# A change to a kernel

A Trainium2 kernel in raw Bass. Each change is traced through the code before it is run; then its result is given, and at the end why.

## The inputs

From the reference program:

~~~python
D_MODEL = 1024
BATCH = 1
SEQ = 1024
DEPTH = 2
NUM_MIXERS = 3
HEAD_DIM = 128
D_INNER = 2 * D_MODEL
MEM_HEADS = 4
MEM_LEN = 256
MIX_HEADS = D_INNER // HEAD_DIM - MEM_HEADS
A_KV_HEADS = MIX_HEADS // 3
A_GROUP = MIX_HEADS // A_KV_HEADS
A_WINDOW = 128
B_GROUPS = ((128, 1), (512, 4), (2048, 16))
NA_ROWS = 8
NA_COLS = 16
GRID_W = 64
ROPE_THETA = 500000.0
ROPE_DIMS = HEAD_DIM // 4
LN_EPS = 1e-5
ALPHA = (2 * DEPTH) ** 0.25
BETA = (8 * DEPTH) ** -0.25
NEG_INF = -1e30
N_A = len(range(0, DEPTH, NUM_MIXERS))
N_B = len(range(1, DEPTH, NUM_MIXERS))
N_C = len(range(2, DEPTH, NUM_MIXERS))
SPLIT_A = (MIX_HEADS * HEAD_DIM, A_KV_HEADS * HEAD_DIM, A_KV_HEADS * HEAD_DIM, MEM_HEADS * HEAD_DIM, D_INNER)
SPLIT_B = (len(B_GROUPS) * MIX_HEADS * HEAD_DIM, MIX_HEADS * HEAD_DIM, MIX_HEADS * HEAD_DIM, MEM_HEADS * HEAD_DIM, D_INNER)
SPLIT_C = (MIX_HEADS * HEAD_DIM, MIX_HEADS * HEAD_DIM, MIX_HEADS * HEAD_DIM, MEM_HEADS * HEAD_DIM, D_INNER)
def setup_inputs(seed: int = 0) -> dict:
    key = jax.random.key(seed)
    ks = jax.random.split(key, 12)
    nrm = jax.random.normal
    f32 = jnp.float32
    x = nrm(ks[0], (BATCH, SEQ, D_MODEL), f32)
    mem = nrm(ks[1], (BATCH, MEM_LEN, D_MODEL), f32)
    w_in_a = nrm(ks[2], (N_A, D_MODEL, sum(SPLIT_A)), f32) * D_MODEL ** -0.5
    sink_a = nrm(ks[3], (N_A, MIX_HEADS), f32)
    w_in_b = nrm(ks[4], (N_B, D_MODEL, sum(SPLIT_B)), f32) * D_MODEL ** -0.5
    w_in_c = nrm(ks[5], (N_C, D_MODEL, sum(SPLIT_C)), f32) * D_MODEL ** -0.5
    rpb_c = nrm(ks[6], (N_C, MIX_HEADS, 2 * NA_ROWS - 1, 2 * NA_COLS - 1), f32) * 0.1
    w_mkv = nrm(ks[7], (DEPTH, D_MODEL, 2 * MEM_HEADS * HEAD_DIM), f32) * D_MODEL ** -0.5
    w_out = nrm(ks[8], (DEPTH, D_INNER, D_MODEL), f32) * (D_INNER ** -0.5 * BETA)
    ln_g = 1.0 + 0.05 * nrm(ks[9], (DEPTH, D_MODEL), f32)
    ln_b = 0.02 * nrm(ks[10], (DEPTH, D_MODEL), f32)
    return {"x": x, "mem": mem, "w_in_a": w_in_a, "sink_a": sink_a, "w_in_b": w_in_b,
            "w_in_c": w_in_c, "rpb_c": rpb_c, "w_mkv": w_mkv, "w_out": w_out,
            "ln_g": ln_g, "ln_b": ln_b}
def setup_inputs(seed=0):
    import zlib
    import numpy as np
    out = dict(_drawn_inputs(seed))
    spreads = {}
    factors = {'mem': 3.847, 'sink_a': 8.0, 'w_mkv': 3.595}
    for name, (base, spread) in spreads.items():
        noise = np.random.default_rng([zlib.crc32(name.encode()), seed]).standard_normal(out[name].shape)
        drawn = base * np.exp(spread * noise) if base else spread * noise
        out[name] = __import__('jax').numpy.asarray(drawn.astype(out[name].dtype))
    for name, factor in factors.items():
        out[name] = (out[name] * factor).astype(out[name].dtype)
    return out
~~~

## The kernel

This version passes the check below. Parts that the changes do not touch are left out, as marked.

~~~python
from contextlib import ExitStack
import numpy as np
import concourse.bass as bass
from concourse import mybir
F32 = mybir.dt.float32
F32R = mybir.dt.float32r
ALU = mybir.AluOpType
ACT = mybir.ActivationFunctionType
P = 128
D = 1024
L = 1024
MEM = 256
DH = 128
HEADS = 12
# ... lines 15 to 27 left out
TILES = L // P
# ... lines 29 to 42 left out
STEPS = 4 * PRODUCTS
PAIRS = (20, 40)
FIRST_PAIR = (0, 20)
# ... lines 46 to 73 left out
def stage_of(g, j):
    layer = layer_of(g)
    return LAYER_STAGE[layer] + PRODUCTS * (g - FIRST_PAIR[layer]) + j
def load_of(g, m):
    layer = layer_of(g)
    return LAYER_LOAD[layer] + 4 * (g - FIRST_PAIR[layer]) + m
def last_stage(load):
    if load < MKV_STAGES:
        return load
    for layer in range(DEPTH):
        if load < OUT_LOAD[layer]:
            g, m = divmod(load - LAYER_LOAD[layer], 4)
            return stage_of(g + FIRST_PAIR[layer], (4, 6, 4, 5)[m])
# ... lines 87 to 91 left out
class Dest:
    def __init__(self, buf, kind, rot=0, order=1):
        self.buf, self.kind, self.rot, self.order = buf, kind, rot, order
        self.rope = kind in ("k", "q")
        self.factor = -SCALE if kind in ("q", "m") else 1.0
    def pieces(self, h):
        first = h * HALF
        if self.order > 1 or first >= self.rot:
            return [(first - self.rot, first, HALF)]
        return [(0, self.rot, HALF - self.rot), (L - self.rot, 0, self.rot)]
    def views(self, h, parts=P):
        buf = self.buf[0:parts, :]
        if self.order > 1:
            d, n = self.order, HALF // self.order
            return [(buf.rearrange("p (r n) -> p r n", r=d)[:, :, h * n:(h + 1) * n],
# ... lines 107 to 109 left out
        return [(buf[:, at:at + n], taker(t - h * HALF, n)) for at, t, n in self.pieces(h)]
class Pair:
    def __init__(self, g, first, second, columns):
        self.g, self.dests, self.columns = g, (first, second), columns
        self.ropes = []
        gates = [e for e in range(2) if self.dests[e].kind == "g"]
# ... lines 116 to 121 left out
class Job:
    def __init__(self, start, tiles, order, values, out, group=0, sink=None, whole=True, stat=0,
                 needs=(), rows=None, gap=2):
        self.gap = gap
        self.start, self.tiles, self.order, self.values, self.out = start, tiles, order, values, out
        self.group, self.sink, self.whole, self.stat = group, sink, whole, stat
        self.needs, self.rows = dict(needs), rows
        self.number = 0
        halves = [t // 4 for t in order]
# ... lines 131 to 137 left out
def encoder(nc, x, mem, w_in_a, sink_a, w_in_b, w_mkv, w_out, ln_g, ln_b,
            rope_cos, rope_sin, mask_a, mask_b, mask_w, mask_b2, identity, out):
    ctx = ExitStack()
    with ctx:
# ... lines 142 to 175 left out
        work = sb("work", [P, WORDS])
# ... lines 177 to 200 left out
        b_q = [at(14336, L), at(0, L), at(1024, L)]
# ... lines 202 to 206 left out
        b_o = [None, at(11264, L), at(12288, L)]
# ... lines 208 to 238 left out
        r5_done = sem("r5_done")
        r2_done = sem("r2_done")
        c12_done = sem("c12_done")
        c22_done = sem("c22_done")
# ... lines 243 to 269 left out
        s_ready = sem("s_ready")
        s_free = sem("s_free")
# ... lines 272 to 330 left out
        for i in range(HEADS):
            add_pair(w_in_b[0], b_col(0, i), Dest(b_q[0], "q", rot=W_B),
                     b_col(1, i), Dest(b_q[1], "q", rot=4 * W_B))
            pairs[-1].ropes = later + [(1, 1, 57), (1, 0, 61)]
            add_pair(w_in_b[0], B_K + i * DH, Dest(b_k, "k", order=4), B_V + i * DH, Dest(b_v, "v"))
            pairs[-1].ropes = soon
            q = Dest(b_q[2], "q", order=16)
# ... lines 338 to 342 left out
        mq_b = [b_vbuf[0], b_q[0], b_q[1], b_k]
        add_pair(w_in_b[0], B_MQ + DH, Dest(mq_b[1], "m"), B_MQ + 2 * DH, Dest(mq_b[2], "m"))
        add_pair(w_in_b[0], B_MQ + 3 * DH, Dest(mq_b[3], "m"), B_G + (HEADS - 1) * DH, gate_b)
        mg_b = [b_q[2], b_k16, b_vbuf[2], b_gate]
# ... lines 347 to 350 left out
        def step_at(layer, pair, s):
            return STEPS * pair + s
        def pair_at(layer, T, offset):
# ... lines 354 to 356 left out
            return pairs[FIRST_PAIR[layer] + n]
# ... lines 358 to 361 left out
        for layer in range(DEPTH):
            for g in range(FIRST_PAIR[layer], FIRST_PAIR[layer] + PAIRS[layer]):
                T0 = step_at(layer, g - FIRST_PAIR[layer], 0)
# ... lines 365 to 374 left out
        def ready(g, e, h):
            if pairs[g].dests[e].rope:
                return rope_done, rope_no[g, e, h] + 1
            return landed(g, e, h)
        def a_tiles(q, k):
            tiles = []
            for t in range(TILES):
                lo, hi = max(t - 1, 0), min(t + 2, TILES)
                m0 = (lo - t + 1) * P
                tiles.append((q[:, t * P:(t + 1) * P], k[:, lo * P:hi * P], (hi - lo) * P,
                              m_a[:, m0:m0 + (hi - lo) * P],
                              [(b, (b - lo) * P) for b in range(lo, hi)]))
            return tiles
        def mem_tiles(q, k, zero):
            return [(q[:, t * P:(t + 1) * P], k, MEM, zero, [(0, 0), (1, P)])
                    for t in range(TILES)]
        def b_tiles(g):
            q, tiles = b_q[g], []
            kd = b_k.rearrange("p (r n) -> p r n", r=4)
            if g == 0:
                for t in range(TILES - 1):
                    tiles.append((q[:, t * P:(t + 1) * P], kd[:, :, 32 * t:32 * t + 64], 2 * P, m_b,
                                  [(t, 0), (t + 1, P)]))
                ends = b_k.rearrange("p (r t n) -> p r t n", r=4, t=TILES)[:, :, 0:TILES:TILES - 1, :]
                tiles.append((q[:, L - P:L], ends, 2 * P, m_w, [(0, 0), (TILES - 1, P)]))
            elif g == 1:
                qd = dilated(q, 4)
                for r in range(4):
                    for e, m in enumerate((m_b, m_w)):
                        tiles.append((qd[:, r, e * P:(e + 1) * P], kd[:, r, :], 2 * P, m,
                                      [(2 * r, 0), (2 * r + 1, P)]))
            else:
                for t in range(TILES):
                    cols = slice(t * P, (t + 1) * P)
                    tiles.append((q[:, cols], b_k16[:, cols], P, m_b2, [(t, 0)]))
            return tiles
        def chunks_of(v):
            return lambda c: v[:, c * P:(c + 1) * P]
        jobs, outcomes, fills = ([], []), ([], []), ({}, {})
        stores, store_done = {name: 0 for name in stored}, {}
        def add_job(layer, pair, s, **kw):
            job = Job(step_at(layer, pair, s), **kw)
            jobs[layer].append(job)
            return job
        def add_outcome(layer, number, o, gate, gate_pair, e, t1, t0, t_store, name, head=None):
            stores[name] += 1
            store_done[layer, number] = stored[name], 16 * stores[name]
            outcomes[layer].append((number, o, gate, gate_pair, e, {1: t1, 0: t0}, t_store, name,
                                    head))
        def free(name):
            return [(stored[name], 16 * stores[name])] if stores[name] else []
        A_ORDER = (5, 6, 7, 4, 3, 2, 1, 0)
        MEM_ORDER = (4, 5, 6, 7, 0, 1, 2, 3)
        for u in range(KV):
            for j in range(GROUP):
                h, gk, gq = u * GROUP + j, 4 * u, 4 * u + 1 + j
                job = add_job(0, 4 * u + 2 + j, 2, tiles=a_tiles(a_q[h % 2], a_k[u % 2]),
                              order=A_ORDER, values=chunks_of(a_vbuf), out=a_o[j], sink=h,
                              stat=h % 3, gap=3,
                              needs={0: [ready(gk, 0, 0), ready(gq, 0, 1)], 4: [ready(gq, 0, 0)]})
                job.free = free(f"o{j}")
                gp = 4 * u + (2, 3, 5)[j] if h < HEADS - 1 else 4 * KV
                T0 = step_at(0, gp, 0)
                add_outcome(0, h, a_o[j], a_gate, gp, 1, T0 + 35, T0 + 36, T0 + 37, f"o{j}")
            first = step_at(0, 4 * u + 2, 0)
            here = [(c22_done, 4 * u + 1), (c21_done, 4 * u + 1)]
            tiles_v = [a_v[:, t * P:(t + 1) * P] for t in range(TILES)]
            fills[0][first] = (here, tiles_v[0:4], a_vbuf, 0)
            fills[0][first + 1] = (here, tiles_v[4:8], a_vbuf, HALF)
        for i, (pair, s) in enumerate(((17, 2), (17, 18), (18, 6), (19, 2))):
            gq = (1, 16, 17, 18)[i]
            e = 1 if i == 0 else 0
            kv, name = a_kv[i % 2], f"o{i % 3}"
            job = add_job(0, pair, s, tiles=mem_tiles(mq_a[i], kv[:, 0:MEM], m_0), order=MEM_ORDER,
                          values=chunks_of(kv[:, MEM:2 * MEM]), out=a_o[i % 3], stat=3,
                          needs={0: [ready(gq, e, 1), (mem_kv_in[i], 16)], 4: [ready(gq, e, 0)]})
            job.free = free(name)
            T0 = step_at(0, (17, 18, 19, 19)[i], 0)
            t1, t0 = (T0 + 31, T0 + 32) if i != 2 else (T0 + 26, T0 + 28)
            add_outcome(0, HEADS + i, a_o[i % 3], a_k[0] if i == 2 else a_gate,
                        (17, 18, 19, 19)[i], 0 if i == 2 else 1, t1, t0, max(t0, t1) + 1, name)
        stores_after = [dict(stores)]
        F = FIRST_PAIR[1]
        for i in range(HEADS):
            pa, pb, pc = F + 3 * i, F + 3 * i + 1, F + 3 * i + 2
            parity = i % 2
            name = "o0" if parity == 0 else "o3"
            after = [(mixed, 10 * i)] if i else []
            job = add_job(1, 3 * i + 2, 2, tiles=b_tiles(0), order=(4, 5, 6, 3, 2, 1, 0, 7),
                          values=chunks_of(b_vbuf[0]), out=b_o0[parity], group=0, whole=False,
# ... lines 465 to 473 stand in the diff
                          values=chunks_of(b_vbuf[2]), rows=(rows_16_in, 32 * (i + 1)),
                          out=b_o[2], group=2, whole=False, stat=2,
                          gap=3 if i < HEADS - 1 else 2,
                          needs={0: [ready(pc, 0, 0), (k16_done, i + 1)]})
            job.free = after
            T0 = step_at(1, 3 * i + 5, 0)
            gp = (F + 3 * i + 5, 1) if i < HEADS - 1 else (F + 37, 1)
            add_outcome(1, i, b_o0[parity], b_gate, gp[0], gp[1], T0 + 44, T0 + 34, T0 + 45, name, i)
            T0 = step_at(1, 3 * i + 2, 0)
            tiles_v = [b_v[:, t * P:(t + 1) * P] for t in range(TILES)]
            fills[1][T0 + 3] = ([(c22_done, pb + 1)], tiles_v[4:8], b_vbuf[0], HALF)
            fills[1][T0 + 4] = ([(c21_done, pb + 1)], tiles_v[0:4], b_vbuf[0], 0)
        kv_b = [b_v[:, 0:HALF], b_vbuf[1][:, 0:HALF], b_vbuf[1][:, HALF:], turned]
        o_b = [(b_o0[0], "o0"), (b_vbuf[0], "vb0"), (b_q[0], "q0"), (b_o0[0], "o0")]
        for i, (pair, s) in enumerate(((37, 18), (38, 6), (38, 22), (39, 10))):
            gq, e = ((None, 0), (F + 36, 0), (F + 36, 1), (F + 37, 0))[i]
            kv, (o, name) = kv_b[i], o_b[i]
            needs = {0: [(mem_kv_in[i], 32)]}
            if i == 0:
                needs[0].append((mq_in, 16))
            else:
                needs[0].append(ready(gq, e, 1))
                needs[4] = [ready(gq, e, 0)]
            job = add_job(1, pair, s, tiles=mem_tiles(mq_b[i], kv[:, 0:MEM], m_b), order=MEM_ORDER,
                          values=chunks_of(kv[:, MEM:2 * MEM]), out=o, stat=3, needs=needs)
            job.free = free(name)
            T0 = step_at(1, (38, 38, 39, 39)[i], 0)
            t1, t0 = ((T0 + 28, T0 + 29), (T0 + 32, T0 + 36), (T0 + 28, T0 + 29),
                      (T0 + 33, T0 + 35))[i]
            add_outcome(1, HEADS + i, o, mg_b[i], F + (38, 38, 39, 39)[i], (0, 1, 0, 1)[i], t1, t0,
                        t0 + 1, name)
        stores_after.append(dict(stores))
        tile_no, x_no, y_no, job_no = {}, {}, {}, 0
        def stat_time(i):
            return step_at(1, 3 * i + 4, 27 if i < HEADS - 1 else 22)
        stats_at = {stat_time(i): i for i in range(HEADS)}
        y_at = ({}, {})
        for layer in range(DEPTH):
            for number, o, gate, gp, e, times, t_store, name, head in outcomes[layer]:
                for h in range(2):
                    assert times[h] not in y_at[layer]
                    y_at[layer][times[h]] = (number, h)
        x_total = 0
        def tile_at(layer, T, lag):
            for job in jobs[layer]:
                n, odd = divmod(T - lag - job.start, job.gap)
                if not odd and 0 <= n < TILES:
                    return job, n
            return None
        for layer in range(DEPTH):
            for job in jobs[layer]:
                job.number, job_no = job_no, job_no + 1
            for T in steps(layer):
                if T in fills[layer]:
                    x_no[layer, T, "fill"], x_total = x_total, x_total + 1
                due = tile_at(layer, T, LAG_T)
                if due is not None:
                    x_no[layer, T, "tile"], x_total = x_total, x_total + 1
                if layer == 1 and T in stats_at:
                    x_no[layer, T, "stat"], x_total = x_total, x_total + 1
                if T in y_at[layer]:
                    y_no[(layer,) + y_at[layer][T]] = len(y_no)
        def tile_count(job, n):
            return job.number * TILES + n
        def norm_count(job, n):
            earlier = 3 * HEADS if job.number > HEADS + MEM_HEADS else 0
            return tile_count(job, n) - earlier * TILES
        def soft_rows_of(i):
            return (r5 if i < HEADS - 1 else turned)[0:3 * TILES, 0:2 * P].rearrange(
                "p (a n) -> p a n", a=2)
        def turned_views(dest, h):
            b = turned[0:ROPE, :]
            if dest.order > 1:
                return [(b.rearrange("p (r n) -> p r n", r=dest.order), dest.views(h, ROPE)[0][1])]
            return [(take(b), take) for _, take in dest.views(h, ROPE)]
        def y_ready(layer, number):
            return max(y_no[layer, number, h] for h in range(2)) + 1
        def x_of_tile(layer, job, n):
            return x_no[layer, job.start + job.gap * n + LAG_T, "tile"]
        def products(layer):
            return STEPS * PAIRS[layer]
        def s_view(layer, b, n, sink=False):
# ... lines 556 to 558 left out
        def p_view(layer, b, n, sink=False):
# ... lines 560 to 563 left out
        def source(n):
            for layer in range(DEPTH):
                j = n - LAYER_STAGE[layer]
                if 0 <= j < PRODUCTS * PAIRS[layer]:
                    g, j = FIRST_PAIR[layer] + j // PRODUCTS, j % PRODUCTS
# ... lines 569 to 582 left out
        def pair_product(n):
            for layer in range(DEPTH):
                j = n - LAYER_STAGE[layer]
                if 0 <= j < PRODUCTS * PAIRS[layer]:
                    return FIRST_PAIR[layer] + j // PRODUCTS, j % PRODUCTS
# ... lines 588 to 647 left out
        def is_late(n):
            piece = out_piece(n)
            return piece is not None and piece[2] in LATE
# ... lines 651 to 673 left out
        def _(sp):
# ... lines 675 to 681 left out
            def weight_piece(load):
# ... lines 683 to 686 left out
                for layer in range(DEPTH):
                    if load < OUT_LOAD[layer]:
                        n, m = divmod(load - LAYER_LOAD[layer], 4)
                        w, c0, c1 = pairs[FIRST_PAIR[layer] + n].columns
# ... lines 691 to 734 left out
            def memory_a(T):
# ... lines 736 to 740 left out
                for i, when in ((0, step_at(0, 17, 26)), (1, step_at(0, 18, 14))):
                    if T == when:
                        sp.wait_ge(pv_done, tile_count(jobs[0][HEADS + i], TILES - 1) + 1)
# ... lines 744 to 761 left out
            def values(T):
                for i in range(HEADS):
# ... lines 764 to 771 left out
                    if T == step_at(1, 3 * i + 2, 14):
                        sp.wait_ge(values_out, 16 * (i + 1))
                        if i > 0:
                            sp.wait_ge(pv_done, tile_count(jobs[1][3 * i - 1], TILES - 1) + 1)
# ... lines 776 to 783 left out
            def exchange(T):
                for i in range(HEADS):
                    s = T - step_at(1, 3 * i + 5, 0)
                    if s == 0:
                        stat = x_no[1, stat_time(i), "stat"]
                        sp.wait_ge(t_free, stat + 1)
# ... lines 790 to 804 left out
                    if s == 18:
# ... lines 806 to 808 left out
                        else:
                            sp.wait_ge(pv_done, tile_count(jobs[1][3 * HEADS], TILES - 1) + 1)
# ... lines 811 to 817 left out
            def memory_b(T):
                if T == step_at(1, 3, 2):
                    sp.wait_ge(c22_done, FIRST_PAIR[1] + 3)
                    sp.wait_ge(c21_done, FIRST_PAIR[1] + 3)
                    nc.sync.dma_start(mq_dram, b_gate).then_inc(spilled, 16)
                if T == step_at(1, 37, 4):
                    sp.wait_ge(pv_done, tile_count(jobs[1][3 * HEADS - 3], TILES - 1) + 1)
# ... lines 825 to 830 left out
                if T == step_at(1, 37, 2):
                    sp.wait_ge(pv_done, tile_count(jobs[1][3 * HEADS - 2], TILES - 1) + 1)
# ... lines 833 to 836 left out
            def run(layer):
                for T in steps(layer):
# ... lines 839 to 845 left out
                    if T == products(layer) - 11:
                        sp.wait_ge(*product_done(FIRST_PAIR[layer] + PAIRS[layer] - 1, 1))
# ... lines 848 to 909 left out
        def _(pool):
# ... lines 911 to 913 left out
            def run(layer):
                for T in steps(layer):
                    if layer == 1:
                        if T == step_at(1, 37, 0):
                            pool.wait_ge(s_free, tile_count(jobs[1][3 * HEADS - 2], TILES - 1) + 1)
# ... lines 919 to 930 left out
        def _(pe):
# ... lines 932 to 960 left out
            def product_begins(g, j):
                layer = layer_of(g)
                first = g == FIRST_PAIR[layer]
# ... lines 964 to 995 left out
            def scores(layer, job, n):
                q, k, size, _, _ = job.tiles[job.order[n]]
                for s, value in job.needs.get(n, ()):
                    pe.wait_ge(s, value)
                count = tile_count(job, n)
                if count >= 2:
                    pe.wait_ge(s_free, count - 1)
                nc.tensor.matmul(SB[count % 2][:, 0:size], q, k, start=True, stop=True
                                 ).then_inc(s_ready, 1)
            def transposes(layer, job, n):
                x_n, count = x_of_tile(layer, job, n), tile_count(job, n)
                size, chunks = job.tiles[job.order[n]][2], job.tiles[job.order[n]][4]
                p = p_view(layer, count % 3, size)
                if job.whole:
# ... lines 1010 to 1018 left out
            def outputs(layer, job, n):
                t, count = job.order[n], tile_count(job, n)
                if n == 0 and job.number > 0:
                    pe.wait_ge(o_free, 2 * job.number)
                if n == 0 and job.rows is not None:
# ... lines 1024 to 1026 left out
                chunks = job.tiles[t][4]
# ... lines 1028 to 1031 left out
            def statistics(T):
                x_n = x_no[1, T, "stat"]
                pe.wait_ge(exp_done, tile_count(jobs[1][3 * stats_at[T] + 2], TILES - 1) + 1)
# ... lines 1035 to 1040 left out
            def run(layer):
                for T in steps(layer):
                    if T < products(layer):
                        g, s = FIRST_PAIR[layer] + T // STEPS, T % STEPS
# ... lines 1045 to 1060 left out
                    if due is not None:
                        outputs(layer, *due)
                    due = tile_at(layer, T, LAG_T)
                    if due is not None:
# ... lines 1065 to 1068 left out
                    if due is not None:
# ... lines 1070 to 1097 left out
            def out_projection(layer):
                g = FIRST_PAIR[layer] + PAIRS[layer] - 1
                tiles = 8 * (jobs[layer][-1].number + 1)
                transposed = max(n for key, n in x_no.items() if key[0] == layer) + 1
                freed = {0: (c21_done, c11_done)[(g + 0) % 2], 1: (c21_done, c11_done)[(g + 1) % 2]}
                copied_out = [(s_free, tiles), (s_free, tiles), (freed[0], g + 1),
                              (t_free, transposed), (t_free, transposed),
                              (o_free, 2 * (jobs[layer][-1].number + 1)),
                              (o_free, 2 * (jobs[layer][-1].number + 1)), (freed[1], g + 1)]
# ... lines 1107 to 1159 left out
        def _(act):
            def split_hi(n):
# ... lines 1162 to 1164 left out
                if before is not None:
# ... lines 1166 to 1209 left out
            def first_part(g, h, j, done):
                dest = pairs[g].dests[0]
# ... lines 1212 to 1214 left out
                if h == 0 and g == FIRST_PAIR[1]:
# ... lines 1216 to 1221 left out
            def fifth_part(layer, g):
                if g > FIRST_PAIR[layer]:
# ... lines 1224 to 1227 left out
                exchanged = sum(1 for i in range(HEADS - 1) if FIRST_PAIR[1] + 3 * i + 5 <= g)
# ... lines 1229 to 1231 left out
                evicted(r5, PB[1 - g % 2][:, :], pairs[g].dests[1].factor).then_inc(r5_done, 1)
            def last_part(g):
                dest = pairs[g].dests[1]
                if g == FIRST_PAIR[1]:
# ... lines 1236 to 1245 left out
            def transposed(layer, job, n):
                x_n, count = x_of_tile(layer, job, n), tile_count(job, n)
                cols = len(job.tiles[job.order[n]][4]) * P
# ... lines 1249 to 1251 left out
            def statistics(T):
                i, x_n = stats_at[T], x_no[1, T, "stat"]
                if i < HEADS - 1:
                    act.wait_ge(c22_done, FIRST_PAIR[1] + 3 * i + 5)
# ... lines 1256 to 1260 left out
            def exponential(layer, job, n):
                t, count = job.order[n], tile_count(job, n)
                size, sink = job.tiles[t][2], job.sink is not None
                act.wait_ge(s_free, count + 1)
                nc.scalar.activation(p_view(layer, count % 3, size, sink),
                                     s_view(layer, count % 3, size, sink), ACT.Exp,
                                     bias=low[:, job.stat, t:t + 1], scale=-1.0,
                                     accum_out=zsum[:, job.stat, t:t + 1]).then_inc(exp_done, 1)
            def placed(job, h):
                b, o = OB[job.bank(h)], job.out
                if job.whole:
                    return [(b[:, :], o[:, h * HALF:(h + 1) * HALF])]
                if job.group == 2:
                    return [(b[:, :].rearrange("p (r n) -> p r n", r=TILES),
                             dilated(o, 16)[:, h * TILES:(h + 1) * TILES, :])]
                if job.group == 1:
# ... lines 1277 to 1284 left out
            def output_half(job, n):
# ... lines 1286 to 1288 left out
                act.wait_ge(pv_done, tile_count(job, n) + 1)
# ... lines 1290 to 1292 left out
            def keys_in_runs(i):
                act.wait_ge(*ready(FIRST_PAIR[1] + 3 * i + 1, 0, 0))
# ... lines 1295 to 1297 left out
            def squashed(key):
# ... lines 1299 to 1303 left out
                nc.scalar.activation(r5, pairs[g].dests[e].buf[:, h * HALF:(h + 1) * HALF], ACT.Tanh,
# ... lines 1305 to 1308 left out
            def y_tile(layer, q):
                slot, (h, e) = q % Y_RAW, Y_ORDER[q]
                act.wait_ge(y_full[slot], 16 * ((layer * 2 * NE + q) // Y_RAW + 1))
                if q == 0:
                    act.wait_ge(*product_done(FIRST_PAIR[layer] + PAIRS[layer] - 1, 2))
# ... lines 1314 to 1320 left out
            def run(layer):
                for T in steps(layer):
                    pair = pair_at(layer, T, 4)
                    if pair is not None:
                        first_part(pair.g, 0, 0, r1_done)
                    pair = pair_at(layer, T, 8)
                    if pair is not None:
                        fifth_part(layer, pair.g)
                    pair = pair_at(layer, T, 12)
                    if pair is not None:
                        first_part(pair.g, 1, 2, r2_done)
                    pair = pair_at(layer, T, STEPS)
                    if pair is not None:
                        last_part(pair.g)
# ... lines 1335 to 1338 left out
                    if due is not None:
# ... lines 1340 to 1343 left out
                    if due is not None:
# ... lines 1345 to 1348 left out
                    if due is not None and due[1] in due[0].done:
# ... lines 1350 to 1408 left out
        def _(dve):
# ... lines 1410 to 1412 left out
            def split_lo(n):
# ... lines 1414 to 1418 left out
                if due is not None and due[1] == 0 and due[0] in FIRST_PAIR:
                    first_sum(due[0])
                if due is not None and due[1] == 1:
# ... lines 1422 to 1498 left out
            def summed(g, e, h, j, bank_, before, done):
                dest = pairs[g].dests[e]
# ... lines 1501 to 1508 left out
            def turn(key):
                g, e, h = key
                dest = pairs[g].dests[e]
# ... lines 1512 to 1517 left out
            def by_cosine(key):
                g, e, h = key
                dve.wait_ge(rope_turned, rope_no[key] + 1)
                for view, take in pairs[g].dests[e].views(h, ROPE):
                    two(view, view, take(cosb[:, h * HALF:(h + 1) * HALF]), ALU.mult)
            def by_sine(key):
                g, e, h = key
                for b, take in turned_views(pairs[g].dests[e], h):
                    mul = two(b, b, take(sinb[:, h * HALF:(h + 1) * HALF]), ALU.mult)
                mul.then_inc(rope_mul, 1)
            def turn_ends(key):
                g, e, h = key
                dest = pairs[g].dests[e]
# ... lines 1531 to 1534 left out
            def gated(key):
                g, e, h = key
                half = pairs[g].dests[e].buf[:, h * HALF:(h + 1) * HALF]
# ... lines 1538 to 1545 left out
            def mask(layer, job, n):
                t, count = job.order[n], tile_count(job, n)
                size, m = job.tiles[t][2:4]
                dve.wait_ge(s_ready, count + 1)
                if layer == 1 and job.whole:
                    dve.wait_ge(zeroed, 1)
                start = 3.0e38 if job.sink is None else sinks_neg[:, job.sink:job.sink + 1]
                s, raw_s = s_view(layer, count % 3, size), SB[count % 2][:, 0:size]
                if layer == 1 and job.group == 0 and not job.whole:
                    raw_s = raw_s.rearrange("p (r n) -> p n r", r=4)
                    s, m = (v.rearrange("p (n r) -> p n r", r=4) for v in (s, m))
                nc.vector.tensor_tensor_reduce(s, raw_s, m, 1.0, start, ALU.add, ALU.min,
                                               low[:, job.stat, t:t + 1]).then_inc(s_free, 1)
            def normalise(layer, job, n):
                t, count, m = job.order[n], tile_count(job, n), norm_count(job, n)
                dve.wait_ge(exp_done, count + 1)
                nc.vector.reciprocal(zinv[:, job.stat, t:t + 1], zsum[:, job.stat, t:t + 1]
                                     ).then_inc(zinv_done, 1)
                p = p_view(layer, count % 3, job.tiles[t][2])
                dve.wait_ge(zinv_done, m + 1)
                nc.vector.tensor_scalar(p, p, zinv[:, job.stat, t:t + 1], None, ALU.mult
                                        ).then_inc(p_done, 1)
            m_tok, z_tok = soft_tok[:, 0], soft_tok[:, 1]
            def for_groups(v):
                return v.unsqueeze(1).broadcast_to([BLOCKS, 3, L // BLOCKS])
            def weights_begin(i):
                n = 11 * i
                dve.wait_ge(soft_back, 96 * (i + 1))
                if i > 0:
                    dve.wait_ge(weight_out, 16 * i)
                for g, d in enumerate(DIL):
                    nc.vector.tensor_copy(
                        soft_tok[:, :, g, :].rearrange("b a (m r) -> b a m r", r=d),
                        soft_in[:, :, g, :].rearrange("b a (r m) -> b a m r", r=d)
                    ).then_inc(comb, 1)
                dve.wait_ge(comb, n + 3)
                nc.vector.tensor_tensor(w_sum, m_tok[:, 0, :], m_tok[:, 1, :], ALU.min
                                        ).then_inc(comb, 1)
                dve.wait_ge(comb, n + 4)
                nc.vector.tensor_tensor(w_sum, w_sum, m_tok[:, 2, :], ALU.min).then_inc(comb, 1)
                dve.wait_ge(comb, n + 5)
                nc.vector.tensor_tensor(weight, for_groups(w_sum), m_tok, ALU.subtract
                                        ).then_inc(comb, 1)
            def weights_end(i):
                n = 11 * i
                dve.wait_ge(comb_exp, i + 1)
                nc.vector.tensor_tensor(z_tok, weight, z_tok, ALU.mult).then_inc(comb, 1)
                dve.wait_ge(comb, n + 7)
                nc.vector.tensor_tensor(w_sum, z_tok[:, 0, :], z_tok[:, 1, :], ALU.add
                                        ).then_inc(comb, 1)
                dve.wait_ge(comb, n + 8)
                nc.vector.tensor_tensor(w_sum, w_sum, z_tok[:, 2, :], ALU.add).then_inc(comb, 1)
                dve.wait_ge(comb, n + 9)
                nc.vector.reciprocal(w_sum, w_sum).then_inc(comb, 1)
                dve.wait_ge(comb, n + 10)
                nc.vector.scalar_tensor_tensor(out=weight, in0=weight, scalar=0.5,
                                               in1=for_groups(w_sum), op0=ALU.mult, op1=ALU.mult
                                               ).then_inc(comb, 1)
            def mix(i, h, part):
                cols, n = slice(h * HALF, (h + 1) * HALF), 10 * i + 5 * h
                o = [o[:, cols] for o in (b_o0[i % 2], b_o[1], b_o[2])]
                if part < 3:
                    if part == 0:
                        dve.wait_ge(weight_in, 16 * (2 * i + h + 1))
                        dve.wait_ge(o_free, 2 * jobs[1][3 * i + 2].number + 2)
                    two(o[part], o[part], wT[:, part, :], ALU.mult).then_inc(mixed, 1)
                elif part == 3:
                    dve.wait_ge(mixed, n + 2)
                    two(o[0], o[0], o[1], ALU.add).then_inc(mixed, 1)
                else:
                    dve.wait_ge(mixed, n + 4)
                    two(o[0], o[0], o[2], ALU.add).then_inc(mixed, 1)
            def output(layer, T):
                number, h = y_at[layer][T]
                _, o, gate, g, e, _, _, _, head = outcomes[layer][number]
                cols = slice(h * HALF, (h + 1) * HALF)
                dve.wait_ge(gate_done, gate_no[g, e, h] + 1)
                if head is not None:
                    dve.wait_ge(mixed, 10 * head + 5 * h + 5)
                    two(o[:, cols], o[:, cols], gate[:, cols], ALU.mult).then_inc(y_done, 1)
                    return
                job = jobs[layer][number if layer == 0 else number + 2 * HEADS]
                dve.wait_ge(o_free, 2 * job.number + 2)
                nc.vector.scalar_tensor_tensor(out=o[:, cols], in0=o[:, cols], scalar=0.5,
                                               in1=gate[:, cols], op0=ALU.mult, op1=ALU.mult
                                               ).then_inc(y_done, 1)
            def y_tile(layer, q):
                slot = y_slot(Y_ORDER[q][1])
                dve.wait_ge(y_hi, layer * 2 * NE + q + 1)
                two(y_split[:, slot, 1, :], y_raw[:, q % Y_RAW, :], y_split[:, slot, 0, :].bitcast(F32),
                    ALU.subtract).then_inc(y_lo, 1)
            def run(layer):
                for T in steps(layer):
                    pair = pair_at(layer, T, 16)
                    if pair is not None:
                        summed(pair.g, 0, 1, 3, PB[1 - pair.g % 2], r2_done, c12_done)
                    pair = pair_at(layer, T, 20)
                    if pair is not None:
                        if pair.g == FIRST_PAIR[1]:
                            dve.wait_ge(rows_out, 16 * TILES)
                        if pair.g == FIRST_PAIR[1] + 5:
                            dve.wait_ge(spilled, 16)
                        summed(pair.g, 1, 1, 4, PB[pair.g % 2], r5_done, c22_done)
                    pair = pair_at(layer, T, 24)
                    if pair is not None:
                        summed(pair.g, 0, 0, 5, PB[1 - pair.g % 2], r1_done, c11_done)
                    first_pair(layer, T)
                    pair = pair_at(layer, T, 23)
                    if pair is not None and pair.g + 1 < FIRST_PAIR[layer] + PAIRS[layer]:
                        fourth_sum(pair.g + 1)
                    for when, weight_sum in ((3, first_sum), (15, third_sum)):
                        pair = pair_at(layer, T, when)
                        if pair is not None and pair.g + 1 < FIRST_PAIR[layer] + PAIRS[layer]:
                            weight_sum(pair.g + 1)
                    for job in jobs[layer]:
                        if job.sink is not None and job.start == T:
                            sink_columns(job)
                    due = tile_at(layer, T, LAG_MASK)
                    if due is not None:
                        mask(layer, *due)
                    due = tile_at(layer, T, LAG_NORM)
                    if due is not None and due[0].whole:
                        normalise(layer, *due)
                    if T < products(layer) and T % 4 == 2:
                        split_lo(LAYER_STAGE[layer] + T // 4 + AHEAD)
                    for part, rotary in enumerate((turn, by_cosine, by_sine, turn_ends)):
                        if T - part in ropes_at[layer]:
                            rotary(ropes_at[layer][T - part])
                    if layer == 1:
                        for i in range(HEADS):
                            s = T - step_at(1, 3 * i + 5, 0)
                            if s == 11:
                                weights_begin(i)
                            if s == 14:
                                weights_end(i)
                            for h, times in ((0, (25, 27, 28, 29, 30)), (1, (39, 40, 41, 42, 43))):
                                if s in times:
                                    mix(i, h, times.index(s))
                    if T in gates_at[layer]:
                        gated(gates_at[layer][T])
                    if T in y_at[layer]:
                        output(layer, T)
                    if T == products(layer) - 2:
                        y_tile(layer, 0)
            def memory_projection():
                for i in range(4):
                    memory_lo(i)
                for n in range(AHEAD):
                    split_lo(n)
                for n in range(MKV_STAGES):
                    split_lo(n + AHEAD)
                    if 4 <= n < 20 and n % 4:
                        (first_token_sum, second_token_sum, fourth_token_sum)[n % 4 - 1](
                            0, (n - 4) // 4)
                    for j, i in x_during(n):
                        x_low(0, j, i)
                third_sum(0)
                fourth_sum(0)
                dve.wait_ge(consts, 2)
                dve.wait_ge(const_in, 16 * 5)
                nc.vector.tensor_scalar(sinks_neg[:, :], sinks[:, :], -1.0, None, ALU.mult
                                        ).then_inc(sink_done, 1)
                dve.wait_ge(sink_done, 1)
            def out_projection(layer):
                def stage(m):
                    if OUT_STAGE[layer] + m < STAGES:
                        split_lo(OUT_STAGE[layer] + m)
                    for q in y_events(m) if m < OUT_STAGES else ():
                        y_tile(layer, q)
                def add(h, b):
                    t, cols = 4 * h + b // 2, slice((b % 2) * HALF, (b % 2 + 1) * HALF)
                    if b % 2 == 0:
                        dve.wait_ge(res_in[t], 16 * (layer + 1))
                    dve.wait_ge(br_ready, layer * 16 + h * 8 + b + 1)
                    nc.vector.scalar_tensor_tensor(out=rows[:, t, cols], in0=rows[:, t, cols],
                                                   scalar=ALPHA, in1=BB[b][:, :],
                                                   op0=ALU.mult, op1=ALU.add).then_inc(z_free, 1)
                def half_statistics(t, k):
                    dve.wait_ge(z_free, 2 * (layer * TILES + t) + k + 1)
                    nc.vector.bn_stats(stats[:, t, k, :], rows[:, t, k * HALF:(k + 1) * HALF]
                                       ).then_inc(ln_stat, 1)
                def moments(t):
                    n = layer * TILES + t
                    dve.wait_ge(ln_stat, 2 * n + 2)
                    nc.vector.bn_aggr(mv[:, t, :], stats[:, t, :, :].rearrange("p a b -> p (a b)")
# ... lines 1731 to 1766 left out
                if layer == 0:
                    third_sum(FIRST_PAIR[1])
                    fourth_sum(FIRST_PAIR[1])
# ... lines 1770 to 1822 left out
~~~

## The check

Each version is built for the chip and then run in the instruction-level simulator with its race detector on. The run must end, and the outputs must be finite and agree with the reference within bounds. A version can fail by a data race, a semaphore race, a deadlock, NaN or inf, wrong values, a read of memory that it has not written, or a refusal by the build. The simulator fills memory that was never written with NaN and refuses most reads of bytes that still belong to an earlier tile.

## Change 1, to the kernel above

~~~diff
--- before.py
+++ after.py
@@ -465,9 +465,9 @@
                           stat=0, gap=3, needs={0: [ready(pa, 0, 0), ready(pb, 0, 1)],
                                          3: [ready(pb, 0, 0)]})
             job.free = free(name)
-            job = add_job(1, 3 * i + 3, 2, tiles=b_tiles(1), order=tuple(range(TILES)),
+            job = add_job(1, 3 * i + 2, 26, tiles=b_tiles(1), order=tuple(range(TILES)),
                           values=chunks_of(b_vbuf[1]), rows=(rows_4_in, 32 * (i + 1)),
-                          out=b_o[1], group=1, whole=False, stat=1,
+                          out=b_o[1], group=1, whole=False, stat=1, gap=3,
                           needs={0: [ready(pa, 1, 0), ready(pb, 0, 0)]})
             job.free = after
             job = add_job(1, 3 * i + 4, 2, tiles=b_tiles(2), order=tuple(range(TILES)),
~~~

### Trace

1. There is one hunk, with two edits to the group-1 job of each layer-1 head. The start goes from `step_at(1, 3 * i + 3, 2)` to `step_at(1, 3 * i + 2, 26)`. The spacing goes from the default `gap=2` to `gap=3`. Touched by timing only: reads of `b_q[1]`, `b_k` and `b_vbuf[1]`, writes of `b_o[1]`, banks `SB`/`OB`, and the counts `s_ready`, `s_free`, `exp_done`, `pv_done`. Shapes, operands and job order stay the same.

2. Length of a pair. The memory jobs start at (37,18), (38,6), (38,22), (39,10), and eight tiles at gap 2 take 16 steps, so STEPS = 28 and PRODUCTS = 7. Count steps from pair 3i+2. Job 0 runs at 2, 5, ..., 23. Group 1 ran at 30, 32, ..., 44 and now runs at 26, 29, ..., 47. Group 2 runs at 58 onwards. `tile_at` meets no overlap, and 23 to 26 is again three steps.

3. Are the inputs there at 26? `ready(pa, 1, 0)` is the rope placed at 61 from pair 3i, step 5 here, with its last part at 8. `ready(pb, 0, 0)` is already needed by job 0 at `3:`. The `rows` wait for `rows_4_in` stays in `outputs`; its load is in left-out lines. The wait still protects the read, so this closes for data.

4. Does `b_o[1]` get overwritten early? `job.free = after` asks `mixed` for 10*i. For i = 1 that is 10, reached by the mixes of head 0 at steps 25 to 30 and 39 to 43. The first half leaves after tile 3, issued at 35 where it was 36. ACT may thus stand before DVE's step 43, but only one step earlier than before. No printed DVE wait up to 43 needs an ACT instruction queued behind that point: `first_part` of half 1 is at step 40, and its sum at 44 comes after the mixes. No cycle is seen; the lag constant is left out.

5. Statistics and slots. Head i-1's statistics fall at step -1 and head i's at 83, so columns `stat=1` are not reused early. Score banks alternate by `count % 2` under `s_free >= count - 1`, and the `%3` slots see spacing of at least three steps here. Fills at 3 and 4 keep their keys. These close.

6. Who next writes `b_q[1]`? `Dest(b_q[1], "q", rot=4 * W_B)` is the second destination of pair 3i+3. DVE runs `pair_at(layer, T, 20)` and `summed(pair.g, 1, 1, 4, ..., r5_done, c22_done)`, writing its half 1 at 28 + 20 = step 48. For i = 0 the writer is local pair 3, for i = 5 pair 18. For i = 11 it is pair 36, whose second destination `mq_b[2]` is also `b_q[1]`.

7. What orders the last score read before that write? Before the change, the last tile was scored at 44 and its mask, which holds `dve.wait_ge(s_ready, count + 1)`, could stand ahead of step 48 in DVE's queue. Now the last score is issued at 47. In DVE's `run`, `summed` stands above `mask` in a step, so a mask lag of one or more puts tile 7's wait behind the write at 48. The lag value is left out.

8. Could the product wait cover it? Product 4 of pair 3i+3 occupies pair steps 16 to 19, here 44 to 47. The Trainium skill's TensorE page states that matmuls finish in program order, so product 4 covers only scores queued before its last matmul. PE's `run` opens with the product branch, and later come `outputs`, then the transposes. The score call is in left-out lines; if it follows the product at step 47, product 4 does not cover it. `r5_done` comes from `fifth_part` at pair step 8, so it is older.

9. Do the bytes overlap? Tile 7 is `qd[:, 3, P:2 * P]`, columns 515, 519, ..., 1023. `pieces(1)` writes 512-rot up to 1024-rot, provided rot is at most 512. The sets share columns for any smaller rotation.

10. Forecast: every counted wait can be met, and the operands are legal. The weak place is tile 7's read of `b_q[1]` at 47 against DVE's overwrite at 48, with no printed wait between them. A data race is the likely first failure. The hidden mask lag and PE call order leave some room for a pass.

Verdict before the run: it fails with a data race (chance of passing: 35 in 100).

### Result

The version failed with a data race.

~~~text
RaceCondition: Single-core race (core 0)
WRITE(work) without proper synchronization with prior op READ(work) which is PE instruction #4210, but this WRITE is only synchronized with PE instructions through #4209.
Prior Instruction I-7017 :  PE Matmult wait:S[s_free]>=142 out=[dt.float32@bank3_set:[[512, 128], [1, 256]]] in=[dt.float32@work_set+2816:[[17152, 128], [1, 256]], dt.float32@work_set+515:[[17152, 128], [4, 128]]] start_tensor_calc=True stop_tensor_calc=True tile_size=(128, 128) tile_position=(0, 0)  update:S[s_ready]++1
Current Instruction I-22435 : DVE TensorScalarPtr wait:S[r5_done]>=24 out=[dt.float32@work_set+256:[[17152, 128], [1, 512]]] in=[dt.float32@bank1_set:[[512, 128], [1, 512]], -0.08838834764831845, dt.float32@work_set+15360:[[17152, 128], [1, 512]]] op0=AluOpType.mult reverse0=False op1=AluOpType.add reverse1=False apply_transpose=False is_tensor_scalar_addr=False is_scalar_tensor_tensor=True is_tensor_tensor_scan=False negate_second_output=False  update:S[c22_done]++1
~~~

## Trying a fix

Steps 6 to 9 found it. `s_free` >= 142 makes the read count 143, job 17's tile 7: head 0, group 1. `r5_done` >= 24 makes the writer pair 23, local pair 3. The DVE write covers columns 256 to 767; the matmul reads 515, 519, up to 1023. PE #4209 is covered, score #4210 is not.

~~~diff
--- before.py
+++ after.py
@@ -1646,4 +1646,7 @@
                         if pair.g == FIRST_PAIR[1] + 5:
                             dve.wait_ge(spilled, 16)
+                        for i in range(HEADS):
+                            if pair.g == FIRST_PAIR[1] + 3 * i + 3:
+                                dve.wait_ge(s_ready, tile_count(jobs[1][3 * i + 1], TILES - 1) + 1)
                         summed(pair.g, 1, 1, 4, PB[pair.g % 2], r5_done, c22_done)
                     pair = pair_at(layer, T, 24)
~~~

The added `s_ready` wait counts tile 7's score, so the overwrite follows it for all twelve heads, pair 36 included. That score seems to stand directly behind the product already awaited, and it needs only tile 5's mask, likely queued before step 48, so no cycle is expected there. Start and gap stay as changed. Remaining risks are a later race in left-out DMA lines and an ACT wait on `mixed` that now stands one step earlier. Chance of passing: 77 in 100.

The patched version passed the check.

The run confirms that DVE's added `s_ready` wait cures the race; the patched version was not run on a chip. It keeps the changed start and gap, and gives up only the freedom of the sum at 48 to start before tile 7's score ends. The forecast's place for that score and its mask timing were guesses at left-out lines. A start at step 25, untried, would put the last score at 46, ahead of product 4's last matmul.

## Why change 1 failed

An engine may overwrite a buffer that another engine reads only after a wait that covers the last read. The Trainium skill's architecture page says the engines run in parallel and unsynchronised access to one memory is a real hazard, so a chip could score overwritten queries (not run). Before the change the last score, at 44, stood ahead of product 4's last matmul at 47, so the sum's wait for that product covered the read.

The trace in hindsight. The forecast was right. Steps 6 to 8 decided it: the write at 48, the last score at 47, and product 4 covering only what stands before its final matmul. The message settles the doubt over PE order, since synchronisation stops one instruction short. Two side claims overreach. Step 5, "head i's at 83": for i = 11 `stat_time` gives 56 + 22 = 78. Step 9, "for any smaller rotation": rotations 509 to 511 end the write before column 515; the message shows 256, so the overlap stands. Steps 4, 7 and 8 rested partly on left-out lags and call order. The patched version keeps the schedule, which settles step 4's deadlock doubt for the simulator; step 3's `rows_4_in` load also passes there.

To carry over. When a job is moved later or its spacing widened, find the next writer of each buffer it reads and check that some wait covers the job's last read (where that writer is on the reader's own engine, a wait or an explicit drain), because a product's completion on PE covers only the matmuls issued before it.
